# A change to a kernel

A Trainium2 kernel in raw Bass. Each change is traced through the code before it is run; then its result is given, and at the end why.

## The inputs

From the reference program:

~~~python
D_MODEL = 1024
BATCH = 1
SEQ = 512
DEPTH = 4
CHUNK = 64
QBLOCK = 128
ROPE_THETA = 10000.0
NORM_EPS = 1e-6
N_MIXERS = 3
A_HEADS = 8
A_QK_DIM = 64
A_V_DIM = 2 * A_QK_DIM
A_WIDTH = A_HEADS * A_V_DIM
A_QK_WIDTH = A_HEADS * 2 * A_QK_DIM
A_IN = 2 * A_QK_WIDTH + A_WIDTH + A_WIDTH
B_WIDTH = D_MODEL
B_CONV = 31
B_IN = 3 * B_WIDTH
C_HEADS = 8
C_NOPE = 128
C_ROPE = 64
C_QK = C_NOPE + C_ROPE
C_V = 128
C_Q_LORA = 256
C_KV_LORA = 128
C_WIDTH = C_HEADS * C_V
C_IN = C_Q_LORA + C_KV_LORA + C_ROPE + C_WIDTH
N_A = (DEPTH + 2) // 3
N_B = (DEPTH + 1) // 3
N_C = DEPTH // 3
DEPTH_2 = 1
EPS = 1e-6
POOL_WINDOWS = (2, 4, 8, 16)
POOL_WIDTH = D_MODEL
POOL_GROUP = POOL_WIDTH // len(POOL_WINDOWS)
LRU_WIDTH = D_MODEL
LRU_BLOCKS = 16
LRU_BLOCK = LRU_WIDTH // LRU_BLOCKS
CONV_WIDTH = 4
LRU_C = 8.0
SB_HEADS = 8
SB_HEAD_DIM = 128
SB_WIDTH = SB_HEADS * SB_HEAD_DIM
Q_BLOCK = 128
N_BRANCH = 3
IN_COLS = POOL_WIDTH + LRU_WIDTH + 3 * SB_WIDTH + N_BRANCH * D_MODEL
def setup_inputs(seed=0):
    out = dict(first_inputs(seed))
    for name, value in second_inputs(seed + 1).items():
        if name != "x":
            out[name + "_2"] = value
    return out
def setup_inputs(seed=0):
    import zlib
    import numpy as np
    out = dict(_drawn_inputs(seed))
    spreads = {}
    factors = {'a_norm_g': 4.236,
     'a_q_norm_g': 8.0,
     'a_k_norm_g': 8.0,
     'a_sub_norm_g': 8.0,
     'b_norm_g': 8.0,
     'b_b_in': 8.0,
     'b_conv_b': 8.0,
     'b_ln_g': 8.0,
     'b_ln_b': 8.0,
     'c_norm_g': 8.0,
     'c_cq_norm_g': 8.0,
     'c_ckv_norm_g': 8.0,
     'c_q_norm_g': 8.0,
     'c_k_norm_g': 8.0,
     'norm_mix_2': 20.537,
     'b_gate_2': 64.0,
     'b_rg_2': 200.0,
     'b_ig_2': 200.0,
     'q_norm_2': 61.849,
     'k_norm_2': 64.0,
     'norm_ffn_2': 20.483,
     'pool_scale_2': 6.674,
     'conv_b_2': 64.0}
    for name, (base, spread) in spreads.items():
        noise = np.random.default_rng([zlib.crc32(name.encode()), seed]).standard_normal(out[name].shape)
        drawn = base * np.exp(spread * noise) if base else spread * noise
        out[name] = __import__('jax').numpy.asarray(drawn.astype(out[name].dtype))
    for name, factor in factors.items():
        out[name] = (out[name] * factor).astype(out[name].dtype)
    return out
~~~

## The kernel

This version passes the check below. Parts that the changes do not touch are left out, as marked.

~~~python
import math
from contextlib import ExitStack
import numpy as np
import concourse.bass as bass
from concourse import mybir
F32 = mybir.dt.float32
F32R = mybir.dt.float32r
BF16 = mybir.dt.bfloat16
ACT = mybir.ActivationFunctionType
ALU = mybir.AluOpType
AX_X = mybir.AxisListType.X
P = 128
SEQ = 512
DM = 1024
DC = DM // P
QT = SEQ // P
HEADS = 8
TPB = 16
EPS = 1e-6
# ... lines 20 to 35 left out
VECS = [
# ... lines 37 to 39 left out
    ("c_norm", 8), ("c_cq_g", 2), ("c_ckv_g", 1), ("c_qn_g", 1), ("c_qr_g", 1), ("c_kn_g", 1), ("c_kr_g", 1),
    ("s_norm", 8), ("s_bgate", 24), ("s_pool_scale", 8), ("s_conv_w", LCONV * 8), ("s_conv_b", 8),
    ("s_brg", 8), ("s_big", 8), ("s_lambda", 8), ("s_qg", 1), ("s_kg", 1), ("f_norm", 8),
]
VEC_AT = {}
# ... lines 45 to 51 stand in the diff
    TABLE_AT[_n] = (sum(c for _, c in TABLES[:[n for n, _ in TABLES].index(_n)]), _c)
N_TABLE = sum(c for _, c in TABLES)
def build(nc: bass.Bass, w_stream, x_in, vec_in, table_in, w_pool_in, w_lru_in, out):
    with ExitStack() as ctx:
        sems = {}
        def S(name):
            if name not in sems:
                sems[name] = ctx.enter_context(nc.semaphore(name.replace(".", "_")))
            return sems[name]
# ... lines 61 to 77 left out
        ident_b = at("ident_b", [P, P], BF16)
        mask_chunk = at("mask_chunk", [P, P], BF16)
        mask_causal = at("mask_causal", [P, P], BF16)
# ... lines 81 to 86 stand in the diff
                                                    ("decay", "neg_decay", "sp_u", "sp_s", "sp_p", "sp_t"))
        work = top[0]
        work_end = nc.sbuf_usable_end
        def V(name, c=0, n=1):
            a = VEC_AT[name][0] + c
            return vec[:, a:a + n] if isinstance(a, int) else vec[:, bass.ds(a, n)]
# ... lines 93 to 99 stand in the diff
                self.prefix, self.at = prefix, start
# ... lines 101 to 106 left out
        def attention_area(kind, ai=0):
# ... lines 108 to 112 left out
            if kind in "AC":
                names += ["rot1", "rot2", "gate"]
            if kind == "A":
                names += ["sq_o"]
            if kind == "C":
# ... lines 118 to 135 stand in the diff
                if kind == "A":
                    b["sub_g"] = A("sub_g", [P, 1])
# ... lines 138 to 144 left out
        B = {"y_hi": b_area("y_hi", [P, DC, SEQ], F32R), "y_lo": b_area("y_lo", [P, DC, SEQ], F32R),
             "conv": b_area("conv", [P, DC, SEQ]), "gate_act": b_area("gate_act", [P, DC, SEQ]),
             "u": b_area("u", [P, CONV - 1 + SEQ])}
# ... lines 148 to 150 left out
        M = {"lru_hi": s_area("lru_hi", [P, DC, SEQ], F32R), "lru_lo": s_area("lru_lo", [P, DC, SEQ], F32R),
# ... lines 152 to 159 left out
        F = {"hi": f_area("hi", [P, FC, SEQ], F32R), "lo": f_area("lo", [P, FC, SEQ], F32R),
             "up": f_area("up", [P, SEQ])}
        PB = ctx.enter_context(nc.psum_tensor("proj", [P, 4, SEQ], F32))
        AX = ctx.enter_context(nc.psum_tensor("aux", [P, 4, SEQ], F32))
# ... lines 164 to 179 left out
        W_AT = [0, 128, 384, 768]
# ... lines 181 to 189 left out
            def enter(self, i, per):
                self.saved, self.per = self.base + self.n, per
                self.base, self.n = self.saved + i * per, 0
# ... lines 193 to 236 left out
        def _(pe):
# ... lines 238 to 242 left out
            def tile(out_ap, slot, j0, hi, lo, kcs, k0=0, k1=None, frees=None, wait_k=None):
                k1 = kcs[-1] if k1 is None else k1
                for kc in kcs:
# ... lines 246 to 249 left out
                    if frees is not None:
                        mm.then_inc(S(f"w_used{frees}"), 1)
                        frees = None
                    pe.matmul(out_ap, wh, lo(kc), start=False, stop=False)
                    mm = pe.matmul(out_ap, wl, hi(kc), start=False, stop=(kc == k1))
                return mm
            K8 = list(range(DC))
            h = (lambda kc: h_hi[:, kc, :], lambda kc: h_lo[:, kc, :])
            def h_ready(r):
# ... lines 259 to 265 stand in the diff
                    pe.wait_ge(S("q_ready"), n)
                    pe.wait_ge(S("k_ready"), n)
                    pe.wait_ge(S("v_ready"), n)
                if t == (1 if kind == "A" else 3):
                    pe.wait_ge(S("bank_drained3"), u3)
                mask = mask_causal if kind == "S" else mask_chunk
                if kind == "A":
                    for m in range(2):
                        half = slice(64 * m, 64 * m + 64)
                        out_ap = AX[:, 2 * (t % 2) + m, 0:N]
# ... lines 276 to 278 left out
                        mm = pe.matmul(AX[:, 2 * (t % 2) + m, rows], ident_b[:], mask[:], start=False, stop=True)
# ... lines 280 to 286 left out
                mm.then_inc(S("scores"), 1)
            def mix(kind, b, n, cur):
                pe.wait_ge(S("wt_copied"), 3 * n)
                if cur:
                    pe.wait_ge(S("k_ready"), n + 1)
                for kb in range(QT):
                    N = (QT - kb) * P
                    mm = pe.matmul(AX[:, 3, kb * P:SEQ], b["v"][:, kb * P:(kb + 1) * P],
                                   b["wt"][:, WT_AT[kb]:WT_AT[kb] + N], start=(kb == 0), stop=(kb == QT - 1))
# ... lines 296 to 302 stand in the diff
                    bank(0, un[0])
                    block_split(0, wn)
                    if kind == "C":
# ... lines 306 to 315 left out
                        tile(PB[:, 0, :], 0, 0, *h, K8, frees=(1 if not (kind == "A" and n_is(n, 0)) else None),
                             wait_k=first_h).then_inc(S("bank_ready0"), 1)
# ... lines 318 to 332 left out
                if cur:
                    if prev:
                        if kind == "S":
                            pe.wait_ge(S("log_w"), 4 * na - 3)
# ... lines 337 to 349 stand in the diff
                        tile(PB[:, 2, :], 0, 8 + e, *ckv, [0]).then_inc(S("bank_ready2"), 1)
                    else:
                        block_split(1, wn)
                        tile(PB[:, 2, :], 1, 0, *h, K8, frees=0).then_inc(S("bank_ready2"), 1)
                    if prev:
                        if kind == "S":
                            pe.wait_ge(S("log_w"), 4 * na)
                        else:
# ... lines 358 to 371 stand in the diff
                        if e == 0:
                            block_split(1, wn)
# ... lines 374 to 403 stand in the diff
                        for t in range(kb, QT):
                            a = WT_AT[kb] - WT_COPY[j][0] + (t - kb) * P
                            mm = pe.transpose(AX[:, j, a:a + P], b["w"][:, W_AT[t] + kb * P:W_AT[t] + (kb + 1) * P], ident)
                    mm.then_inc(S("turned"), 1)
# ... lines 408 to 437 left out
            def heads(kind, phase, b, r):
# ... lines 439 to 452 left out
                n, na = n0 + HEADS, na0 + HEADS
                def last(step):
# ... lines 455 to 457 left out
                    elif step == 1:
# ... lines 459 to 465 stand in the diff
                        out_sum(b, na)
# ... lines 467 to 470 left out
            def attention_layer(kind, phase, b, r):
                last = heads(kind, phase, b, r)
                y, y_wait = y_of(b, HEAD0[phase] + HEADS)
                project_out(*plan[phase + "o"], y, y_wait, last)
            pe.wait_ge(S("tab_landed"), 16)
            pe.wait_ge(S("consts"), 3)
            attention_layer("A", "A0", area["A", 0], 0)
            w0, u0 = plan["B"]
            statistics(1)
            with pe.Fori(0, 2) as i:
                for k in range(12):
# ... lines 482 to 486 left out
                    tile(PB[:, b_, :], slot, j, *h, K8, frees=(1 - slot if k % 2 == 0 else None),
# ... lines 488 to 498 stand in the diff
            b = area["C", 0]
            w0, u0 = plan["Ci"]
            for k in range(4):
# ... lines 502 to 505 left out
                tile(PB[:, k, :], slot, 8 * (k % 2), *h, K8, frees=(1 - slot if k % 2 == 0 else None),
                     wait_k=h_ready(2) if k == 0 else None).then_inc(S(f"bank_ready{k}"), 1)
# ... lines 508 to 519 stand in the diff
            attention_layer("A", "A1", area["A", 1], 3)
# ... lines 521 to 586 left out
            with pe.Fori(0, 2) as i:
                for m in range(4):
                    bank(m, u0[m] + i)
                    for kc in range(FC):
# ... lines 591 to 594 left out
                        if pos % TPB == 0:
                            block_split(slot, w0 + 3 * i + blk // 2)
                            frees = 1 - slot
                        if m == 0:
                            pe.wait_ge(S("f_lo"), kc + 1)
                        mm = tile(PB[:, m, :], slot, pos % TPB - kc, lambda q: F["hi"][:, q, :],
                                  lambda q: F["lo"][:, q, :], [kc], k0=0, k1=FC - 1, frees=frees)
                    mm.then_inc(S(f"bank_ready{m}"), 1)
# ... lines 603 to 611 stand in the diff
                        act.wait_ge(S(f"x_landed{m // 4}"), 16)
                    else:
                        act.wait_ge(S(f"bank_drained{m % 4}"), u[m % 4] + m // 4 + 1)
                    act.activation(h_hi[:, m, :], x[:, m, :], ACT.Copy, scale=V(norm, m)).then_inc(S("h_hi"), 1)
# ... lines 616 to 623 stand in the diff
                    if kind == "S":
                        z, p = AX[:, t, 0:N], b["p"][t % 2][:, 0:N]
                        act.wait_ge(S("scores"), j + 1)
                        if t >= 2:
                            act.wait_ge(S("log_w"), 4 * na - 4 + t - 1)
                        step(act.activation(p, z, ACT.Abs))
                        step(act.activation(p, p, ACT.Exp, scale=-1.0))
                        act.activation(p, p, ACT.Ln, bias=one[:]).then_inc(S("log1p"), 1)
# ... lines 632 to 642 left out
                def final_exp(t):
                    N = N_OF[t]
# ... lines 645 to 659 left out
                if cur:
                    act.wait_ge(S("bank_drained1"), un[1] + (2 if kind == "C" and e == 0 else 1))
                    act.activation(b["sq_k"][:], b["kn"][:], ACT.Square).then_inc(S("k_squared"), 1)
                if prev:
                    for t in (2, 3):
                        softmax(t)
                    if kind == "S":
                        for t in (2, 3):
# ... lines 668 to 680 stand in the diff
                        act.activation(b["wt"][:, a:a + size], AX[:, j, 0:size], ACT.Copy).then_inc(S("wt_copied"), 1)
                    if kind == "A":
# ... lines 683 to 691 stand in the diff
                        act.wait_ge(S("mixed"), n)
# ... lines 693 to 695 left out
                    act.activation(b["y_hi"][:, idx, :], src, ACT.Copy).then_inc(S("y_hi"), 1)
# ... lines 697 to 702 stand in the diff
                if kind == "C":
                    def pair_body(p, first, per=None):
                        for e in range(2):
                            un = [u0[0] + 2 * p + e, u0[1] + 3 * p + (2 if e else 0), u0[2] + 2 * p + e, u0[3] + 2 * p + e]
# ... lines 707 to 719 stand in the diff
            act.wait_ge(S("vec_landed"), 16)
            act.wait_ge(S("bias_set"), 1)
            prepare(0, "a0_norm")
            def lambda_exp(b, r):
                act.wait_ge(S("lam_dots"), r)
                act.activation(b["lam"][:, 2:4], b["lam"][:, 0:2], ACT.Exp).then_inc(S("lam_exp"), 1)
# ... lines 726 to 729 left out
            with act.Fori(0, 2) as i:
                for c in range(4):
                    k = 3 * c
                    act.wait_ge(S(f"bank_drained{(k + 1) % 4}"), u0[(k + 1) % 4] + 3 * i + (k + 1) // 4 + 1)
                    act.activation(B["bn"][:], B["bn"][:], ACT.Sigmoid, bias=V("b_bias", 8 + 4 * i + c))\
                        .then_inc(S("b_sigmoid"), 1)
                    act.wait_ge(S(f"bank_drained{(k + 2) % 4}"), u0[(k + 2) % 4] + 3 * i + (k + 2) // 4 + 1)
# ... lines 737 to 750 stand in the diff
                    act.activation(B["an" if s_ % 2 else "act"][:], B["conv"][:, s_, :], ACT.Silu,
                                   scale=V("b_ln_g", s_), bias=V("b_ln_b", s_)).then_inc(S("b_act"), 1)
                if s_ >= 1:
                    act.wait_ge(S("b_y"), s_)
                    act.activation(B["y_hi"][:, s_ - 1, :], B["conv"][:, s_ - 1, :], ACT.Copy).then_inc(S("b_y_hi"), 1)
            prepare(2, "c_norm", plan["Bo"][1])
            b, u0 = area["C", 0], plan["Ci"][1]
# ... lines 758 to 766 stand in the diff
            heads("C", "C", b)
# ... lines 768 to 772 left out
            act.activation(sp_u[:], sp_u[:], ACT.Exp, scale=-1.0).then_inc(S("lambda_exp"), 1)
# ... lines 774 to 822 left out
            with act.Fori(0, FC // 2) as i:
                for j in range(2):
                    act.wait_ge(S(f"bank_drained{2 * j}"), u0[2 * j] + i + 1)
                    act.activation(sq_x[j][:], sq_x[j][:], ACT.Silu).then_inc(S("f_gate"), 1)
                for j in range(2):
                    act.wait_ge(S("f_val"), 2 * i + j + 1)
                    act.activation(F["hi"][:, 2 * i + j, :], sq_x[j][:], ACT.Copy).then_inc(S("f_hi"), 1)
        @block.vector
        def _(v):
            step = Steps(v, S("vector_step"))
            TT, STT, TS = v.tensor_tensor, v.scalar_tensor_tensor, v.tensor_scalar
            def evacuate(b_, n_used, dst, scaled=True):
                v.wait_ge(S(f"bank_ready{b_}"), n_used + 1)
                ins = TT(dst, PB[:, b_, :], rstd[:], ALU.mult) if scaled else v.tensor_copy(dst, PB[:, b_, :])
                ins.then_inc(S(f"bank_drained{b_}"), 1)
            def prepare(r, norm, u=None):
                for m in range(DC):
                    if u is None:
                        v.wait_ge(S(f"x_landed{m // 4}"), 16)
                    else:
                        n_used = u[m % 4] + m // 4
                        v.wait_ge(S(f"bank_ready{m % 4}"), n_used + 1)
                        TT(x[:, m, :], PB[:, m % 4, :], x[:, m, :], ALU.add).then_inc(S(f"bank_drained{m % 4}"), 1)
# ... lines 846 to 849 left out
                    if m == 0:
                        v.tensor_copy(sq_sum[:], sq_x[0][:]).then_inc(S("x_sum"), 1)
# ... lines 852 to 870 stand in the diff
                    if kind == "A":
# ... lines 872 to 875 left out
                def weights(t):
                    N = N_OF[t]
# ... lines 878 to 887 left out
                def stick(t):
                    N = N_OF[t]
# ... lines 890 to 920 left out
                if cur:
# ... lines 922 to 949 stand in the diff
                    if kind == "C":
                        v.wait_ge(S("mixed"), n)
# ... lines 952 to 964 left out
            def heads(kind, phase, b):
                _, u0 = plan[phase]
                n0, na0 = HEAD0[phase], AHEAD0.get(phase, 0)
                if kind == "C":
                    def pair_body(p, first):
                        for e in range(2):
                            un = [u0[0] + 2 * p + e, u0[1] + 3 * p + (2 if e else 0), u0[2] + 2 * p + e, u0[3] + 2 * p + e]
# ... lines 972 to 984 stand in the diff
            def differential(b, j, depth):
                lam0 = 0.8 - 0.6 * math.exp(-0.3 * depth)
# ... lines 987 to 996 stand in the diff
            def recurrence_decay():
                v.wait_ge(S("lambda_exp"), 1)
                u, s, p, t = sp_u[:], sp_s[:], sp_p[:], sp_t[:]
                step(TS(t, u, 2.0, None, ALU.add))
# ... lines 1001 to 1008 left out
                step(TS(t, V("s_lambda", 0, DC), -1.0, 0.0, ALU.mult, ALU.max))
                step(STT(p, p, 2.0, t, ALU.mult, ALU.add))
                step(TS(neg_decay[:], p, 8.0, None, ALU.mult))
                v.tensor_scalar(decay[:], p, -8.0, None, ALU.mult).then_inc(S("decay_ready"), 1)
            v.wait_ge(S("vec_landed"), 16)
            prepare(0, "a0_norm")
            v.wait_ge(S("tab_landed"), 16)
            v.tensor_copy(ident_b[:], ident).then_inc(S("consts"), 1)
            v.tensor_copy(mask_chunk[:], T("mask_chunk")).then_inc(S("consts"), 1)
            v.tensor_copy(mask_causal[:], T("mask_causal")).then_inc(S("consts"), 1)
            differential(area["A", 0], 0, 0)
            v.wait_ge(S("rstd_ready"), 1)
            heads("A", "A0", area["A", 0])
            prepare(1, "b_norm", plan["A0o"][1])
            step(v.memset(B["u"][:, 0:CONV - 1], 0.0))
            v.wait_ge(S("rstd_ready"), 2)
            u0 = plan["B"][1]
# ... lines 1026 to 1046 left out
            v.wait_ge(S("b_mean"), 1)
# ... lines 1048 to 1053 stand in the diff
                if 1 <= s_ <= DC:
                    c = s_ - 1
                    v.wait_ge(S("b_act"), c + 1)
                    TT(B["conv"][:, c, :], B["an" if c % 2 else "act"][:], B["gate_act"][:, c, :], ALU.mult).then_inc(S("b_y"), 1)
                if s_ >= 2:
                    c = s_ - 2
                    v.wait_ge(S("b_y_hi"), c + 1)
                    TT(B["y_lo"][:, c, :], B["conv"][:, c, :], B["y_hi"][:, c, :].bitcast(F32), ALU.subtract)\
# ... lines 1062 to 1081 stand in the diff
                v.wait_ge(S("cin_hi"), j + 1)
                TT(lo, b[src][:], hi.bitcast(F32), ALU.subtract).then_inc(S("cin_lo"), 1)
            heads("C", "C", b)
            prepare(3, "a1_norm", plan["Co"][1])
            differential(area["A", 1], 1, 3)
            v.wait_ge(S("rstd_ready"), 4)
# ... lines 1088 to 1094 stand in the diff
            u0 = plan["S2a"][1]
            pool, merged = b["pool"], M["merged"]
            for g, w in enumerate(WINDOWS):
# ... lines 1098 to 1193 left out
def kernel(**inputs):
# ... lines 1195 to 1223 left out
    rope = w[:, 3 * P:3 * P + 64]
# ... lines 1225 to 1263 left out
        at, count = VEC_AT[name]
# ... lines 1265 to 1301 left out
    def put_table(name, a):
        at, count = TABLE_AT[name]
        table[:, at:at + count] = a
    frequency = (1.0 / (f32(10000.0) ** (np.arange(0, 64, 2, dtype=f32) / f32(64)))).astype(f32)
    angle = (np.arange(SEQ, dtype=f32)[None, :] * frequency[np.arange(P) % 32][:, None]).astype(f32)
# ... lines 1307 to 1315 stand in the diff
            turn[m + 32, m] = -1.0
        else:
            turn[m - 32, m] = 1.0
    put_table("turn", turn)
# ... lines 1320 to 1334 left out
        args.append(nc.dram_tensor(name, a.shape, F32, kind="ExternalInput").ap())
# ... lines 1336 to 1339 left out
~~~

## The check

Each version is built for the chip and then run in the instruction-level simulator with its race detector on. The run must end, and the outputs must be finite and agree with the reference within bounds. A version can fail by a data race, a semaphore race, a deadlock, NaN or inf, wrong values, a read of memory that it has not written, or a refusal by the build. The simulator fills memory that was never written with NaN and refuses most reads of bytes that still belong to an earlier tile. The race detector takes semaphore waits and drains, with what follows from them, as order. Queue order serves between TensorE's matmuls and transposes, except in the row-tile case below; on another engine it does not order a compute instruction's write after an earlier compute instruction's read, whatever the distance. It also counts as data races, when nothing orders them, two engines on one PSUM bank and 32-partition quadrant, reads included; two matmuls from different row tiles of one tiling mode into one bank and quadrant; and two Pool instructions in which different Q7 cores both read or both write the same 16 partitions, the cores being counted from each operand's start partition. A wait on an engine's compute instruction covers its earlier compute instructions. Most reads of SBUF or PSUM bytes last written under another tensor's name are refused, padding included.

## Change 1, to the kernel above

~~~diff
--- before.py
+++ after.py
@@ -45,7 +45,7 @@
 for _n, _c in VECS:
     VEC_AT[_n] = (sum(c for _, c in VECS[:[n for n, _ in VECS].index(_n)]), _c)
 N_VEC = sum(c for _, c in VECS)
-TABLES = [("cos", SEQ), ("sin", SEQ), ("ident", P), ("ones", P), ("groups", P), ("turn", P),
+TABLES = [("cos", SEQ), ("sin", SEQ), ("ident", P), ("mean128", P), ("mean64", P), ("turn", P),
           ("mask_chunk", P), ("mask_causal", P), ("inv_count", 4 * 16)]
 TABLE_AT = {}
 for _n, _c in TABLES:
@@ -81,6 +81,7 @@
         rstd = at("rstd", [P, SEQ])
         sq_x = [at(f"sq_x{i}", [P, SEQ]) for i in range(2)]
         sq_sum = at("sq_sum", [P, SEQ])
+        y_mean = sq_sum
         eps = at("eps", [P, 1])
         one = at("one", [P, 1])
         decay, neg_decay, sp_u, sp_s, sp_p, sp_t = (at(name, [P, DC]) for name in
@@ -93,7 +94,7 @@
         def T(name):
             a, n = TABLE_AT[name]
             return tab[:, a:a + n]
-        ident, ones, groups, turn = T("ident"), T("ones"), T("groups"), T("turn")
+        ident, mean128, mean64, turn = T("ident"), T("mean128"), T("mean64"), T("turn")
         cos, sin = T("cos"), T("sin")
         class Area:
             def __init__(self, prefix, start=work):
@@ -118,18 +119,17 @@
                 names += ["qrn", "sq_r", "q_rope", "k_rope"]
                 b["cq_hi"], b["cq_lo"] = A("cq_hi", [P, 2, SEQ], F32R), A("cq_lo", [P, 2, SEQ], F32R)
                 b["ckv_hi"], b["ckv_lo"] = A("ckv_hi", [P, SEQ], F32R), A("ckv_lo", [P, SEQ], F32R)
-            if kind == "S":
-                names += ["newton"]
             for s in names:
                 b[s] = A(s, [P, SEQ])
-            n_p = {"A": 4, "C": 2, "S": 6}[kind]
+            b["root_q"], b["root_k"], b["root_o"], b["root_r"] = b["q"], b["k"], b["out"], b.get("rot2")
+            n_p = {"A": 4, "C": 2, "S": 5}[kind]
             b["p"] = [A(f"p{i}", [P, SEQ]) for i in range(n_p)]
             b["w"] = A("w", [P, 1280])
             b["wt"] = A("wt", [P, 1280])
             b["neg_max"] = A("neg_max", [P, 8])
             b["sums"] = A("sums", [P, 8])
             b["rsum"] = A("rsum", [P, 8])
-            b["gq"] = A("gq", [P, 2])
+            b["gq"], b["gk"] = A("gq", [P, 2]), A("gk", [P, 2])
             if kind in "AC":
                 b["turn_q"] = A("turn_q", [P, P])
                 b["turn_k"] = A("turn_k", [P, P])
@@ -259,7 +259,7 @@
                 return lambda kc: pe.wait_ge(S("h_lo"), DC * r + kc + 1)
             def statistics(r):
                 pe.wait_ge(S("x_sum"), DC * (r + 1))
-                pe.matmul(AX[:, 3, :], ones, sq_sum[:], start=True, stop=True).then_inc(S("x_summed"), 1)
+                pe.matmul(AX[:, 3, :], mean128, sq_sum[:], start=True, stop=True).then_inc(S("x_summed"), 1)
             def scores(kind, b, n, t, e, u3):
                 rows, N = slice(t * P, (t + 1) * P), N_OF[t]
                 if t == 0:
@@ -296,7 +296,7 @@
                 mm.then_inc(S("mixed"), 1)
             def out_sum(b, na):
                 pe.wait_ge(S("o_squared"), na)
-                pe.matmul(AX[:, 1, :], ones, b["sq_o"][:], start=True, stop=True).then_inc(S("o_summed"), 1)
+                pe.matmul(AX[:, 1, :], mean128, b["sq_o"][:], start=True, stop=True).then_inc(S("o_summed"), 1)
             def head(kind, b, n, na, wn, un, cur, prev, e=0, pair=None, r=None):
                 first_h = h_ready(r) if r is not None else None
                 if cur:
@@ -337,13 +337,13 @@
                         else:
                             pe.wait_ge(S("scores_out"), 4 * n - (3 if kind == "C" and e == 1 else 1))
                     pe.wait_ge(S("q_squared"), n + 1)
-                    sums_of = groups if kind == "A" else ones
+                    sums_of = mean64 if kind == "A" else mean128
                     pe.matmul(AX[:, 0, :], sums_of, b["sq_q"][:], start=True, stop=True).then_inc(S("q_summed"), 1)
                     if kind == "A":
                         pe.matmul(AX[:, 1, :], b["turn_q"][:], b["qn"][:], start=True, stop=True).then_inc(S("q_turned"), 1)
                     if kind == "C" and e == 0:
                         pe.wait_ge(S("qr_squared"), pair + 1)
-                        pe.matmul(AX[:, 1, :], groups, b["sq_r"][:], start=True, stop=True).then_inc(S("qr_summed"), 1)
+                        pe.matmul(AX[:, 1, :], mean64, b["sq_r"][:], start=True, stop=True).then_inc(S("qr_summed"), 1)
                         pe.matmul(AX[:, 2, :], b["turn_q"][:], b["qrn"][:], start=True, stop=True).then_inc(S("qr_turned"), 1)
                     bank(2, un[2])
                     if kind == "C":
@@ -358,14 +358,15 @@
                             pe.wait_ge(S("scores_out"), 4 * n)
                     pe.wait_ge(S("k_squared"), n + 1)
                     if kind == "A":
-                        pe.matmul(AX[:, 2, :], groups, b["sq_k"][:], start=True, stop=True).then_inc(S("k_summed"), 1)
+                        pe.matmul(AX[:, 2, :], mean64, b["sq_k"][:], start=True, stop=True).then_inc(S("k_summed"), 1)
                         pe.matmul(AX[:, 3, :], b["turn_k"][:], b["kn"][:], start=True, stop=True).then_inc(S("k_turned"), 1)
                     else:
-                        pe.matmul(AX[:, 3, :], ones, b["sq_k"][:], start=True, stop=True).then_inc(S("k_summed"), 1)
+                        pe.matmul(AX[:, 3, :], mean128, b["sq_k"][:], start=True, stop=True).then_inc(S("k_summed"), 1)
                 if prev:
                     if kind == "C" and cur and e == 0:
                         pe.wait_ge(S("qr_ready"), pair + 1)
-                    turn_weights(kind, b, n, cur)
+                    if not cur:
+                        turn_weights(kind, b, n, cur, (0, 1, 2))
                 if cur:
                     bank(3, un[3])
                     if kind == "C":
@@ -374,30 +375,32 @@
                         tile(PB[:, 3, :], 1, 8 * e, *h, K8[:4], k1=7, frees=(0 if e == 1 else None))
                     else:
                         tile(PB[:, 3, :], 1, 8, *h, K8[:4], k1=7)
-                if prev:
-                    mix(kind, b, n, cur)
+                if prev and cur:
+                    turn_weights(kind, b, n, cur, (0, 1))
                 if cur:
                     tile(PB[:, 3, :], 1, 8 * e if kind == "C" else 8, *h, K8[4:]).then_inc(S("bank_ready3"), 1)
-                if prev and kind == "A":
-                    out_sum(b, na)
-                if cur:
-                    wait_v = un[2] + 1
-                    pe.wait_ge(S("bank_drained2"), wait_v)
+                if prev and cur:
+                    turn_weights(kind, b, n, cur, (2,))
+                if cur:
+                    pe.wait_ge(S("bank_drained2"), un[2] + 1)
                     if prev:
                         pe.wait_ge(S("wt_copied"), 3 * n - 2)
-                    elif kind != "S":
-                        pe.wait_ge(S("q_rs"), n + 1)
-                    if kind == "S" or not prev:
+                    else:
                         pe.wait_ge(S("q_ready"), n + 1)
                     for j in range(QT):
                         mm = pe.transpose(AX[:, 0, j * P:(j + 1) * P], b["v_t"][:, j * P:(j + 1) * P], ident)
                     mm.then_inc(S("v_turned"), 1)
+                if prev:
+                    mix(kind, b, n, cur)
+                    if kind == "A":
+                        out_sum(b, na)
             def n_is(n, value):
                 return isinstance(n, int) and n == value
-            def turn_weights(kind, b, n, cur):
+            def turn_weights(kind, b, n, cur, groups):
                 pe.wait_ge(S("weights"), 4 * n)
-                frees = {"A": ["q_rs", "q_ready", "k_rs"], "C": ["q_rs", None, None], "S": ["q_ready", None, None]}[kind]
-                for j, kbs in enumerate([(0,), (1,), (2, 3)]):
+                frees = {"A": ["q_ready", "q_ready", "k_ready"], "C": ["q_ready", None, None], "S": ["q_ready", None, None]}[kind]
+                for j in groups:
+                    kbs = ((0,), (1,), (2, 3))[j]
                     if cur and frees[j]:
                         pe.wait_ge(S(frees[j]), n + 1)
                     for kb in kbs:
@@ -459,7 +462,7 @@
                         scores(kind, b, n, 2, 0, u0[3] + HEADS)
                         scores(kind, b, n, 3, 0, u0[3] + HEADS)
                     elif step == 2:
-                        turn_weights(kind, b, n, False)
+                        turn_weights(kind, b, n, False, (0, 1, 2))
                     elif step == 3:
                         mix(kind, b, n, False)
                     elif kind == "A":
@@ -488,11 +491,11 @@
                          wait_k=h_ready(1) if k == 0 else None).then_inc(S(f"bank_ready{b_}"), 1)
             for c in range(DC):
                 pe.wait_ge(S("conv_done"), c + 1)
-                mm = pe.matmul(AX[:, 0, :], ones, B["conv"][:, c, :], start=(c == 0), stop=(c == DC - 1))
+                mm = pe.matmul(AX[:, 0, :], mean128, B["conv"][:, c, :], start=(c == 0), stop=(c == DC - 1))
             mm.then_inc(S("mean_summed"), 1)
             for c in range(DC):
                 pe.wait_ge(S("b_squared"), c + 1)
-                pe.matmul(AX[:, 1, :], ones, B["sq" if c % 2 else "bn"][:], start=(c == 0), stop=(c == DC - 1))\
+                pe.matmul(AX[:, 1, :], mean128, B["sq" if c % 2 else "bn"][:], start=(c == 0), stop=(c == DC - 1))\
                     .then_inc(S("b_summed"), 1)
             y = (lambda kc: B["y_hi"][:, kc, :], lambda kc: B["y_lo"][:, kc, :])
             project_out(*plan["Bo"], y, lambda kc: pe.wait_ge(S("b_y_lo"), kc + 1))
@@ -508,12 +511,12 @@
                 if k == 0:
                     statistics(2)
             pe.wait_ge(S("cin_squared"), 2)
-            pe.matmul(AX[:, 0, :], ones, b["sq_q"][:], start=True, stop=False)
-            pe.matmul(AX[:, 0, :], ones, b["sq_k"][:], start=False, stop=True).then_inc(S("cin_summed"), 1)
+            pe.matmul(AX[:, 0, :], mean128, b["sq_q"][:], start=True, stop=False)
+            pe.matmul(AX[:, 0, :], mean128, b["sq_k"][:], start=False, stop=True).then_inc(S("cin_summed"), 1)
             pe.wait_ge(S("cin_squared"), 3)
-            pe.matmul(AX[:, 1, :], ones, b["v"][:], start=True, stop=True).then_inc(S("cin_summed"), 1)
+            pe.matmul(AX[:, 1, :], mean128, b["v"][:], start=True, stop=True).then_inc(S("cin_summed"), 1)
             pe.wait_ge(S("cin_squared"), 4)
-            pe.matmul(AX[:, 2, :], groups, b["sq_r"][:], start=True, stop=True).then_inc(S("cin_summed"), 1)
+            pe.matmul(AX[:, 2, :], mean64, b["sq_r"][:], start=True, stop=True).then_inc(S("cin_summed"), 1)
             pe.wait_ge(S("rstd_ready"), 3)
             pe.matmul(AX[:, 3, :], b["turn_k"][:], b["k"][:], start=True, stop=True).then_inc(S("cin_summed"), 1)
             attention_layer("C", "C", b, 2)
@@ -603,9 +606,12 @@
         @block.scalar
         def _(act):
             step = Steps(act, S("scalar_step"))
-            def inverse_root(out_ap, sums, count, event):
-                step(act.activation(out_ap, sums, ACT.Ln, bias=eps[:], scale=1.0 / count))
-                act.activation(out_ap, out_ap, ACT.Exp, scale=-0.5).then_inc(S(event), 1)
+            LOG_EXP = "natural_log_exp_and_others"
+            act.preload_act_table_set(LOG_EXP)
+            def inverse_root(y, squared, means, scale, event):
+                step(act.activation(y, means, ACT.Ln, bias=eps[:], scale=scale))
+                step(act.activation(y, y, ACT.Exp, scale=-0.5))
+                act.activation(squared, y, ACT.Square).then_inc(S(event), 1)
             def prepare(r, norm, u=None):
                 for m in range(DC):
                     if u is None:
@@ -616,8 +622,9 @@
                     if m >= 2:
                         act.wait_ge(S("x_sum"), DC * r + m - 1)
                     act.activation(sq_x[m % 2][:], x[:, m, :], ACT.Square).then_inc(S("x_squared"), 1)
+                act.preload_act_table_set(LOG_EXP)
                 act.wait_ge(S("x_summed"), r + 1)
-                inverse_root(rstd[:], AX[:, 3, :], DM, "rstd_ready")
+                inverse_root(rstd[:], sq_x[0][:], AX[:, 3, :], P / DM, "rstd_first")
             def head(kind, b, n, na, un, cur, prev, idx=None, e=0, pair=None):
                 def softmax(t):
                     N, j = N_OF[t], 4 * n - 4 + t
@@ -668,13 +675,13 @@
                             final_exp(t)
                 if cur:
                     act.wait_ge(S("q_summed"), n + 1)
-                    inverse_root(b["sq_q"][:], AX[:, 0, :], 64 if kind == "A" else 128, "q_rs")
+                    inverse_root(b["sq_q"][:], b["root_q"][:], AX[:, 0, :], 1.0, "q_rs")
                     if kind == "C" and e == 0:
                         act.wait_ge(S("qr_summed"), pair + 1)
-                        inverse_root(b["sq_r"][:], AX[:, 1, :], 64, "qr_rs")
+                        inverse_root(b["sq_r"][:], b["root_r"][:], AX[:, 1, :], 1.0, "qr_rs")
                     act.wait_ge(S("k_summed"), n + 1)
                     k_sums = AX[:, 2, :] if kind == "A" else AX[:, 3, :]
-                    inverse_root(b["sq_k"][:], k_sums, 64 if kind == "A" else 128, "k_rs")
+                    inverse_root(b["sq_k"][:], b["root_k"][:], k_sums, 1.0, "k_rs")
                 if prev:
                     for j, (a, size) in enumerate(WT_COPY):
                         act.wait_ge(S("turned"), 3 * n - 3 + j + 1)
@@ -683,9 +690,11 @@
                         act.wait_ge(S("mixed"), n)
                         act.activation(b["sq_o"][:], AX[:, 3, :], ACT.Square).then_inc(S("o_squared"), 1)
                         act.wait_ge(S("o_summed"), na)
-                        inverse_root(b["sq_o"][:], AX[:, 1, :], P, "o_rs")
+                        inverse_root(b["sq_o"][:], b["root_o"][:], AX[:, 1, :], 1.0, "o_rs")
                 if cur:
                     act.wait_ge(S("v_turned"), n + 1)
+                    if prev:
+                        act.wait_ge(S("mixed"), n)
                     act.activation(b["v"][:], AX[:, 0, :], ACT.Copy).then_inc(S("v_ready"), 1)
                 if prev:
                     if kind == "S":
@@ -697,6 +706,7 @@
                 if cur and kind != "S":
                     act.wait_ge(S("bank_drained3"), un[3] + 1)
                     act.activation(b["gate"][:], b["gate"][:], ACT.Silu).then_inc(S("gate_act"), 1)
+                    act.preload_act_table_set(LOG_EXP)
             def heads(kind, phase, b):
                 _, u0 = plan[phase]
                 n0, na0 = HEAD0[phase], AHEAD0.get(phase, 0)
@@ -707,13 +717,13 @@
                             head(kind, b, n0 + 2 * p + e, 0, un, True, not (first and e == 0), 2 * p + e - 1, e, p)
                     pair_body(0, True)
                     with act.Fori(1, HEADS // 2) as p:
-                        step.enter(p - 1, 5)
+                        step.enter(p - 1, 10)
                         pair_body(p, False)
                     step.leave(HEADS // 2 - 1)
                 else:
                     head(kind, b, n0, na0, u0, True, False)
                     with act.Fori(1, HEADS) as i:
-                        step.enter(i - 1, {"A": 3, "S": 10}[kind])
+                        step.enter(i - 1, {"A": 6, "S": 12}[kind])
                         head(kind, b, n0 + i, na0 + i, [a + i for a in u0], True, True, i - 1)
                     step.leave(HEADS - 1)
                 head(kind, b, n0 + HEADS, na0 + HEADS, None, False, True, HEADS - 1)
@@ -737,14 +747,15 @@
                     act.activation(B["gate_act"][:, 4 * i + c, :], B["gn"][:], ACT.Silu, bias=V("b_bias", 16 + 4 * i + c))\
                         .then_inc(S("b_gate"), 1)
             act.wait_ge(S("mean_summed"), 1)
-            act.activation(B["mean"][:], AX[:, 0, :], ACT.Copy, scale=1.0 / DM).then_inc(S("b_mean"), 1)
+            act.activation(B["mean"][:], AX[:, 0, :], ACT.Copy, scale=P / DM).then_inc(S("b_mean"), 1)
+            act.preload_act_table_set(LOG_EXP)
             for c in range(DC):
                 act.wait_ge(S("b_centred"), c + 1)
                 if c >= 2:
                     act.wait_ge(S("b_summed"), c - 1)
                 act.activation(B["sq" if c % 2 else "bn"][:], B["conv"][:, c, :], ACT.Square).then_inc(S("b_squared"), 1)
             act.wait_ge(S("b_summed"), DC)
-            inverse_root(B["rs_v"][:], AX[:, 1, :], DM, "b_rs")
+            inverse_root(B["rs_v"][:], B["gn"][:], AX[:, 1, :], P / DM, "b_rs")
             for s_ in range(DC + 1):
                 if s_ < DC:
                     act.wait_ge(S("b_normed"), s_ + 1)
@@ -758,9 +769,9 @@
             for k, (sq, src) in enumerate([("sq_q", "qn"), ("sq_k", "kn"), ("v", "q"), ("sq_r", "k")]):
                 act.wait_ge(S(f"bank_drained{k}"), u0[k] + 1)
                 act.activation(b[sq][:], b[src][:], ACT.Square).then_inc(S("cin_squared"), 1)
-            for j, (buf, count) in enumerate([("sq_q", 256), ("v", 128), ("sq_r", 64)]):
+            for j, (buf, root, scale) in enumerate([("sq_q", "out", 0.5), ("v", "v_t", 1.0), ("sq_r", "root_r", 1.0)]):
                 act.wait_ge(S("cin_summed"), j + 1)
-                inverse_root(b[buf][:], AX[:, j, :], count, "cin_rs")
+                inverse_root(b[buf][:], b[root][:], AX[:, j, :], scale, "cin_rs")
             for j, (dst, src) in enumerate([(b["cq_hi"][:, 0, :], "qn"), (b["cq_hi"][:, 1, :], "kn"), (b["ckv_hi"][:], "q")]):
                 act.wait_ge(S("cin_val"), j + 1)
                 act.activation(dst, b[src][:], ACT.Copy).then_inc(S("cin_hi"), 1)
@@ -852,19 +863,21 @@
                     else:
                         v.wait_ge(S("x_sum"), DC * r + m)
                         TT(sq_sum[:], sq_sum[:], sq_x[m % 2][:], ALU.add).then_inc(S("x_sum"), 1)
+                v.wait_ge(S("rstd_first"), r + 1)
+                newton(rstd[:], sq_x[0][:], AX[:, 3, :], P / DM)
+                TS(rstd[:], rstd[:], -0.5, None, ALU.mult).then_inc(S("rstd_ready"), 1)
             def rope(b, xn, g, turned, rs, dst, event, count):
                 step(STT(b["rot1"][:], xn, g, cos, ALU.mult, ALU.mult))
                 step(TT(b["rot2"][:], turned, sin, ALU.mult))
                 step(TT(b["rot1"][:], b["rot1"][:], b["rot2"][:], ALU.add))
                 TT(dst, b["rot1"][:], rs, ALU.mult).then_inc(S(event), 1)
                 v.wait_ge(S(event), count)
-            def newton(b, sums, y, count):
-                m, t = b["newton"][:], b["p"][5][:]
-                step(TS(m, sums, 1.0 / count, EPS, ALU.mult, ALU.add))
-                step(TT(t, y, y, ALU.mult))
-                step(TT(t, t, m, ALU.mult))
-                step(TS(t, t, -0.5, 1.5, ALU.mult, ALU.add))
-                step(TT(y, y, t, ALU.mult))
+            def newton(y, squared, means, scale=1.0, count=None):
+                if scale != 1.0:
+                    step(TS(y_mean[:], means, scale, None, ALU.mult))
+                    means = y_mean[:]
+                step(STT(squared, means, EPS, squared, ALU.add, ALU.mult))
+                step(STT(y, squared, -3.0, y, ALU.add, ALU.mult))
             def head(kind, b, n, na, un, cur, prev, idx=None, e=0, pair=None, i=None):
                 def row_max(t):
                     v.wait_ge(S("scores"), 4 * n - 4 + t + 1)
@@ -922,28 +935,28 @@
                     if kind == "C" and e == 0:
                         v.wait_ge(S("qr_rs"), pair + 1)
                         v.wait_ge(S("qr_turned"), pair + 1)
+                        newton(b["sq_r"][:], b["root_r"][:], AX[:, 1, :])
                         rope(b, b["qrn"][:], b["gq"][:, 1:2], AX[:, 2, :], b["sq_r"][:], b["q_rope"][:], "qr_ready", pair + 1)
                     v.wait_ge(S("q_rs"), n + 1)
+                    newton(b["sq_q"][:], b["root_q"][:], AX[:, 0, :])
                     if kind == "A":
                         v.wait_ge(S("q_turned"), na + 1)
                         rope(b, b["qn"][:], b["gq"][:, 0:1], AX[:, 1, :], b["sq_q"][:], b["q"][:], "q_ready", n + 1)
                     else:
-                        if kind == "S":
-                            newton(b, AX[:, 0, :], b["sq_q"][:], P)
                         STT(b["q"][:], b["qn"][:], b["gq"][:, 0:1], b["sq_q"][:], ALU.mult, ALU.mult).then_inc(S("q_ready"), 1)
                     evacuate(2, un[2], b["v_t"][:], kind != "C")
                     v.wait_ge(S("k_rs"), n + 1)
+                    newton(b["sq_k"][:], b["root_k"][:], AX[:, 2 if kind == "A" else 3, :])
                     if kind == "A":
                         v.wait_ge(S("k_turned"), na + 1)
-                        rope(b, b["kn"][:], V(f"a{b['layer']}_kg"), AX[:, 3, :], b["sq_k"][:], b["k"][:], "k_ready", n + 1)
-                    else:
-                        if kind == "S":
-                            newton(b, AX[:, 3, :], b["sq_k"][:], P)
-                        STT(b["k"][:], b["kn"][:], V("s_kg" if kind == "S" else "c_kn_g"), b["sq_k"][:], ALU.mult, ALU.mult)\
+                        rope(b, b["kn"][:], b["gk"][:, 0:1], AX[:, 3, :], b["sq_k"][:], b["k"][:], "k_ready", n + 1)
+                    else:
+                        STT(b["k"][:], b["kn"][:], b["gk"][:, 0:1], b["sq_k"][:], ALU.mult, ALU.mult)\
                             .then_inc(S("k_ready"), 1)
                 if prev:
                     if kind == "A":
                         v.wait_ge(S("o_rs"), na)
+                        newton(b["sq_o"][:], b["root_o"][:], AX[:, 1, :])
                         step(TT(b["out"][:], AX[:, 3, :], b["sq_o"][:], ALU.mult))
                         v.wait_ge(S("gate_act"), n)
                         STT(b["out"][:], b["out"][:], b["sub_g"][:], b["gate"][:], ALU.mult, ALU.mult).then_inc(S("out"), 1)
@@ -972,13 +985,13 @@
                             head(kind, b, n0 + 2 * p + e, 0, un, True, not (first and e == 0), 2 * p + e - 1, e, p)
                     pair_body(0, True)
                     with v.Fori(1, HEADS // 2) as p:
-                        step.enter(p - 1, 11)
+                        step.enter(p - 1, 21)
                         pair_body(p, False)
                     step.leave(HEADS // 2 - 1)
                 else:
                     head(kind, b, n0, na0, u0, True, False, i=0)
                     with v.Fori(1, HEADS) as i:
-                        step.enter(i - 1, {"A": 15, "S": 18}[kind])
+                        step.enter(i - 1, {"A": 21, "S": 12}[kind])
                         head(kind, b, n0 + i, na0 + i, [a + i for a in u0], True, True, i - 1, i=i)
                     step.leave(HEADS - 1)
                 head(kind, b, n0 + HEADS, na0 + HEADS, None, False, True, HEADS - 1)
@@ -987,10 +1000,11 @@
                 step(TT(b["lprod"][:], V(f"a{j}_lq", 0, P), V(f"a{j}_lk", 0, P), ALU.mult))
                 v.tensor_reduce(b["lam"][:, 0:2], b["lprod"][:].rearrange("p (a d) -> p a d", a=2), AX_X, ALU.add)\
                     .then_inc(S("lam_dots"), 1)
-                step(TS(b["gq"][:, 0:1], V(f"a{j}_qg"), 64 ** -0.5, None, ALU.mult))
+                step(TS(b["gq"][:, 0:1], V(f"a{j}_qg"), -0.5 * 64 ** -0.5, None, ALU.mult))
+                step(TS(b["gk"][:, 0:1], V(f"a{j}_kg"), -0.5, None, ALU.mult))
                 step(TS(b["turn_q"][:], turn, b["gq"][:, 0:1], None, ALU.mult))
-                step(TS(b["turn_k"][:], turn, V(f"a{j}_kg"), None, ALU.mult))
-                step(TS(b["sub_g"][:], V(f"a{j}_sub"), 1.0 - lam0, None, ALU.mult))
+                step(TS(b["turn_k"][:], turn, b["gk"][:, 0:1], None, ALU.mult))
+                step(TS(b["sub_g"][:], V(f"a{j}_sub"), -0.5 * (1.0 - lam0), None, ALU.mult))
                 v.wait_ge(S("lam_exp"), j + 1)
                 step(TS(b["lam"][:, 3:4], b["lam"][:, 3:4], -lam0, None, ALU.add))
                 step(TT(b["lam"][:, 4:5], b["lam"][:, 3:4], b["lam"][:, 2:3], ALU.subtract))
@@ -1048,6 +1062,8 @@
             for c in range(DC):
                 TT(B["conv"][:, c, :], B["conv"][:, c, :], B["mean"][:], ALU.subtract).then_inc(S("b_centred"), 1)
             v.wait_ge(S("b_rs"), 1)
+            newton(B["rs_v"][:], B["gn"][:], AX[:, 1, :], P / DM)
+            step(TS(B["rs_v"][:], B["rs_v"][:], -0.5, None, ALU.mult))
             for s_ in range(DC + 2):
                 if s_ < DC:
                     TT(B["conv"][:, s_, :], B["conv"][:, s_, :], B["rs_v"][:], ALU.mult).then_inc(S("b_normed"), 1)
@@ -1062,20 +1078,26 @@
                         .then_inc(S("b_y_lo"), 1)
             prepare(2, "c_norm", plan["Bo"][1])
             b, u0 = area["C", 0], plan["Ci"][1]
-            step(TS(b["gq"][:, 0:1], V("c_qn_g"), 192 ** -0.5, None, ALU.mult))
-            step(TS(b["gq"][:, 1:2], V("c_qr_g"), 192 ** -0.5, None, ALU.mult))
+            step(TS(b["gq"][:, 0:1], V("c_qn_g"), -0.5 * 192 ** -0.5, None, ALU.mult))
+            step(TS(b["gq"][:, 1:2], V("c_qr_g"), -0.5 * 192 ** -0.5, None, ALU.mult))
+            step(TS(b["gk"][:, 0:1], V("c_kn_g"), -0.5, None, ALU.mult))
+            step(TS(b["gk"][:, 1:2], V("c_kr_g"), -0.5, None, ALU.mult))
             step(TS(b["turn_q"][:], turn, b["gq"][:, 1:2], None, ALU.mult))
-            step(TS(b["turn_k"][:], turn, V("c_kr_g"), None, ALU.mult))
+            step(TS(b["turn_k"][:], turn, b["gk"][:, 1:2], None, ALU.mult))
             v.wait_ge(S("rstd_ready"), 3)
             for k, dst in enumerate(["qn", "kn", "q", "k"]):
                 evacuate(k, u0[k], b[dst][:])
             for j, (buf, g, rs) in enumerate([("qn", V("c_cq_g", 0), "sq_q"), ("kn", V("c_cq_g", 1), "sq_q"),
                                               ("q", V("c_ckv_g"), "v")]):
                 v.wait_ge(S("cin_rs"), (1, 1, 2)[j])
+                if j != 1:
+                    newton(b[rs][:], b["v_t" if j else "out"][:], AX[:, j // 2, :], (0.5, None, 1.0)[j])
+                    step(TS(b[rs][:], b[rs][:], -0.5, None, ALU.mult))
                 STT(b[buf][:], b[buf][:], g, b[rs][:], ALU.mult, ALU.mult).then_inc(S("cin_val"), 1)
             v.wait_ge(S("cin_rs"), 3)
             v.wait_ge(S("cin_summed"), 4)
-            rope(b, b["k"][:], V("c_kr_g"), AX[:, 3, :], b["sq_r"][:], b["k_rope"][:], "k_rope", 1)
+            newton(b["sq_r"][:], b["root_r"][:], AX[:, 2, :])
+            rope(b, b["k"][:], b["gk"][:, 1:2], AX[:, 3, :], b["sq_r"][:], b["k_rope"][:], "k_rope", 1)
             for j, (src, hi, lo) in enumerate([("qn", b["cq_hi"][:, 0, :], b["cq_lo"][:, 0, :]),
                                                ("kn", b["cq_hi"][:, 1, :], b["cq_lo"][:, 1, :]),
                                                ("q", b["ckv_hi"][:], b["ckv_lo"][:])]):
@@ -1088,7 +1110,8 @@
             heads("A", "A1", area["A", 1])
             prepare(4, "s_norm", plan["A1o"][1])
             b = area["S", 0]
-            step(TS(b["gq"][:, 0:1], V("s_qg"), P ** -0.5, None, ALU.mult))
+            step(TS(b["gq"][:, 0:1], V("s_qg"), -0.5 * P ** -0.5, None, ALU.mult))
+            step(TS(b["gk"][:, 0:1], V("s_kg"), -0.5, None, ALU.mult))
             recurrence_decay()
             v.wait_ge(S("rstd_ready"), 5)
             heads("S", "S", b)
@@ -1307,9 +1330,9 @@
     put_table("cos", np.cos(angle))
     put_table("sin", np.sin(angle))
     put_table("ident", np.eye(P))
-    put_table("ones", 1.0)
+    put_table("mean128", 1.0 / P)
     q, k = np.arange(P)[:, None], np.arange(P)[None, :]
-    put_table("groups", (q // 64 == k // 64))
+    put_table("mean64", (q // 64 == k // 64) / 64.0)
     turn = np.zeros((P, P), f32)
     for m in range(P):
         if m % 64 < 32:
~~~

### Trace

1. Hunks in order.
- Tables `ones`/`groups` become `mean128`/`mean64` (1/128, 1/64).
- `y_mean` aliases `sq_sum`.
- Area: `newton` and one `p` of S go; `root_q/k/o/r` alias `q`, `k`, `out`, `rot2`; `gk` is added.
- PE: `statistics`, `out_sum` and head sums use the new tables. `turn_weights` takes a group list and waits `q_ready`/`k_ready`. The V transposes move ahead of `mix`.
- PE B and C input sums use the new tables.
- Act: `inverse_root` gains a step and a `Square` into a root buffer. `prepare` signals `rstd_first` instead of `rstd_ready`. Table preloads are added; Fori step counts become 10, 6, 12; `v_ready` waits `mixed`.
- DVE: `prepare` waits `rstd_first`, runs `newton` and signals `rstd_ready`. `newton` becomes two operations; counts become 21, 21, 12. Gains get a factor -0.5.
- Host: table values.

2. Is the algebra right? `(means+EPS)*y²`, minus 3, times y, equals -2·y·(1.5 - 0.5·m·y²). The consumers carry -0.5: `gq`, `gk`, `sub_g`, both turn matrices through `gq`/`gk`, and explicit multiplies for `rstd`, `rs_v`, `sq_q` and `v` in the C input. Scales: 1024 channels give P/DM on a 1/128 matrix, and 256 channels give 0.5. In `rope` each of the two terms carries one gain, the turned one through its turn matrix, and is then multiplied by the root, so the factor -2 cancels once. The values hold.

3. Do the loop step counts agree? Act A: three roots of two steps, 6. Act C: five roots per pair, 10. Act S: 10 held two root steps, now four, so 12. DVE A: 15 + 3·2 = 21. DVE C: 11 + 5·2 = 21. DVE S: 18 - 10 + 4 = 12. All agree with the printed constants.

4. Is `b["q"]` still being read when Act writes the square there? Act has gone through softmax t=3 of the previous head, which needs its scores; those matmuls read q and k. The writes of `root_q` and `root_k` follow those waits. In the calls with `cur`, `out` was last read by DVE before later DVE evacuations that Act waits on through `bank_drained`. `rot2` is covered the same way. For `B["gn"]`, Act's own earlier Silu read comes before `step(Ln)`, whose wait covers earlier Act instructions. In the C input, `j=0` uses `out` with bank 0 and `j=2` uses `v_t` with bank 1, matching Act's list.

5. AX banks in a head. Bank 0: DVE `newton` reads it before `q_ready`, and `turn_weights` group 0 waits `q_ready`. Bank 2 in A waits `k_ready`; bank 3 is guarded by `mix`'s wait on `k_ready`. The V transpose into bank 0 waits `wt_copied` 3n-2, the copy of group 0. Those close.

6. Bank 1 in A: is the new `newton(b["sq_o"][:], b["root_o"][:], AX[:, 1, :])` ordered before the next writer? The next `scores` at t=0, m=1 writes `AX[:, 1, 0:N]` after `q_ready`, `k_ready` and `v_ready` only. The first two are earlier DVE instructions. `v_ready` is Act's, after `o_rs`, and says nothing about DVE's read that follows `o_rs`. `bank_drained3` would cover it if gate evacuation follows the output part, but for A it is waited at t=1, not t=0. Lines between the bank 0 tile and the scores are left out, so this stays an open possible race.

7. The new wait inside DVE's `prepare`, first call. Act `prepare(0, ...)`: `act.wait_ge(S("x_summed"), r + 1)`, value 1, then `inverse_root(..., "rstd_first")`. DVE `prepare(0, "a0_norm")`: sums eight chunks, bringing `x_sum` to 8, then `v.wait_ge(S("rstd_first"), r + 1)`, value 1. So DVE needs Act, and Act needs `x_summed` = 1.

8. Who raises `x_summed`? `statistics(r)`, by `.then_inc(S("x_summed"), 1)` on TensorE. Where is `statistics(0)`? The PE main sequence begins with `pe.wait_ge(S("tab_landed"), 16)` and `pe.wait_ge(S("consts"), 3)`, then `attention_layer("A", "A0", area["A", 0], 0)`. These stand directly after the printed definition of `attention_layer`, and `statistics(1)` comes later. The call for r=0 is thus inside the layer, behind the `consts` wait.

9. Who raises `consts` to 3? The DVE sequence: `prepare(0, "a0_norm")`, `v.wait_ge(S("tab_landed"), 16)`, then three `tensor_copy` instructions into `ident_b`, `mask_chunk` and `mask_causal`, each `.then_inc(S("consts"), 1)`. The diff does not touch that order. Before the change `prepare(0)` ended with the last `x_sum` increment and let DVE go on to the copies, taking `rstd_ready` only after `differential`.

10. By hand after the change: `x_sum` = 8, `x_squared` = 8, `consts` = 0, `x_summed` = 0, `rstd_first` = 0. DVE stands at `rstd_first` >= 1. Act stands at `x_summed` >= 1. PE stands at `consts` >= 3. DVE executes its stream in order, so the three copies behind its wait are never issued. Could another engine raise `consts`? The threshold of 3 matches the three DVE copies, and no other printed line raises it. The cycle DVE → Act → PE → DVE is closed.

11. Do later rounds have the same cycle? `prepare(1)` waits `rstd_first` 2, from `statistics(1)`, which PE issues before any `rstd`-dependent evacuation. For r=2, PE issues `statistics(2)` after the k=0 tile, whose bank does not need the new `rstd`. Only the first call blocks.

12. Sharing `sq_sum` as `y_mean`: PE's read of it precedes `x_summed`, and DVE writes it after `rstd_first`, so the alias is ordered.

13. Weighing. The deadlock at start-up is met on every schedule, before any attention head runs, so it precedes the possible bank 1 race of step 6. The forecast is that the run stalls with PE waiting on `consts`, Act on `x_summed` and DVE on `rstd_first`.

Verdict before the run: it deadlocks (chance of passing: 3 in 100).

### Result

The version deadlocked.

~~~text
DeadlockException: Deadlock detected!
simulate(): machine quiescent with 29 timeline(s) still parked — deadlock:
  core 0 I-293: parked on SemWait { wait: SyncWait { sync_type: semaphore, id: 116, ant_name: Some("w_used0"), wait_mode: sem_ge_reg, wait_value: None, wait_reg: Some("Pool_Pool___fori_282_i_snap_285") }, receive_overhead_ns: 8 }
  core 0 I-312: parked on SemWait { wait: SyncWait { sync_type: semaphore, id: 119, ant_name: Some("consts"), wait_mode: sem_ge_imm, wait_value: Some(3), wait_reg: None }, receive_overhead_ns: 12 }
  core 0 I-4708: parked on SemWait { wait: SyncWait { sync_type: semaphore, id: 123, ant_name: Some("x_summed"), wait_mode: sem_ge_imm, wait_value: Some(1), wait_reg: None }, receive_overhead_ns: 8 }
[cut]
~~~

## Trying a fix

Steps 7 to 10 name the cycle: I-312 parks on `consts` >= 3, I-4708 on `x_summed` >= 1; DVE's `rstd_first` park falls in the cut. The copies must precede `prepare(0)`. Step 6's bank 1 read also needs the `bank_drained3` wait at t=0.

~~~diff
--- before.py
+++ after.py
@@ -267,5 +267,5 @@
                     pe.wait_ge(S("k_ready"), n)
                     pe.wait_ge(S("v_ready"), n)
-                if t == (1 if kind == "A" else 3):
+                if t == (0 if kind == "A" else 3):
                     pe.wait_ge(S("bank_drained3"), u3)
                 mask = mask_causal if kind == "S" else mask_chunk
@@ -1026,9 +1026,9 @@
                 v.tensor_scalar(decay[:], p, -8.0, None, ALU.mult).then_inc(S("decay_ready"), 1)
             v.wait_ge(S("vec_landed"), 16)
-            prepare(0, "a0_norm")
             v.wait_ge(S("tab_landed"), 16)
             v.tensor_copy(ident_b[:], ident).then_inc(S("consts"), 1)
             v.tensor_copy(mask_chunk[:], T("mask_chunk")).then_inc(S("consts"), 1)
             v.tensor_copy(mask_causal[:], T("mask_causal")).then_inc(S("consts"), 1)
+            prepare(0, "a0_norm")
             differential(area["A", 0], 0, 0)
             v.wait_ge(S("rstd_ready"), 1)
~~~

The copies need only the table load, so `consts` reaches 3, TensorE issues `statistics(0)`, and Act can raise `rstd_first`. For A, the gate's drain likely follows the output part, since it refills `gate`; waiting for it at t=0 orders `newton` before bank 1 is rewritten. The t=0 call may pass another `u3` on left-out lines, and a race over a reused root buffer may have been hidden. Both seem less likely than a pass. Chance of passing: 77 in 100.

The patched version passed the check.

The pass confirms that `consts` no longer closes a cycle; the patched version was not run on a chip. The moved copies cure the deadlock, but the vector engine's first chunk sums now wait for the table load. The copies need not precede all of `prepare(0)`, as the try said: with TensorE's order kept, standing ahead of its wait on `rstd_first` is enough. The printed messages show the parked waits on `consts` and `x_summed`; the one on `rstd_first` follows from the code. The `bank_drained3` edit rests on left-out lines and no run tested it alone, so "also needs" is not proven; it makes kind A's t=0 scores wait for bank 3's drain.

## Why change 1 failed

The rule comes from the code: an engine's stream does not pass its own unmet wait, so an increment that others need before they can meet a wait must stand ahead of that wait in the stream. Before the change, the vector engine's `prepare(0)` held no wait on `x_summed`'s successors, so the copies behind it did not depend on TensorE. A chip would hang too (not run): the Trainium skill's "Debugging Trainium Hangs" page names unsatisfiable semaphore waits as a usual cause of kernel-level hangs.

The trace in hindsight. The forecast was right, by the true cause. Steps 7 to 10 decided it and hold.

Step 8 inferred where `statistics(0)` is called, a left-out line; the parked `x_summed` wait fits it, and so does the pass once the copies stand first. Step 11 worked only rounds 1 and 2, yet said "Only the first call blocks"; the patched version, whose start-up edit concerns only round 0, bears that out.

Step 6's open race on AX bank 1 is not settled: the failing run stops earlier, and the patched version moved the `bank_drained3` wait in the same try. Lines between the bank 0 tile and the scores are left out, so the printed lines do not show whether the race was there.

To carry over. When a wait is added to an engine's stream, list what the same engine issues after it, for each call if the wait stands in a helper, and check that no engine on the way to that wait's increment first needs any of it.
